# A change to a kernel

A Trainium2 kernel in raw Bass. Each change is traced through the code before it is run; then its result is given, and at the end why.

## The inputs

From the reference program:

~~~python
D_MODEL = 1024
BATCH = 1
SEQ = 1024
DEPTH = 2
DEC_BATCH = 1
DEC_SEQ = 64
PAST_LEN = 512
CHUNK = 64
HEAD_DIM = 64
N_EVEN = (DEPTH + 1) // 2
N_ODD = DEPTH // 2
EPS = 1e-6
ROPE_THETA = 10000.0
A_HEADS = 8
A_KV_HEADS = 2
IDX_HEADS = 8
IDX_DIM = 64
IDX_W_SCALE = (IDX_HEADS * IDX_DIM) ** -0.5
TOPK_MAX = 256
QBLOCK = 128
B_HEADS = 8
B_LEFT_CHUNKS = 8
B_WINDOW = B_LEFT_CHUNKS * CHUNK
B_MAX_REL = 128
C_HEADS = 16
C_KV_HEADS = 2
C_WINDOW = 128
C_LEFT_CHUNKS = C_WINDOW // CHUNK
D_FF = -(-8 * D_MODEL // (3 * 256)) * 256
EVEN_SIZES = (A_HEADS * HEAD_DIM, A_KV_HEADS * HEAD_DIM, A_KV_HEADS * HEAD_DIM,
              IDX_HEADS * IDX_DIM, IDX_DIM, IDX_HEADS,
              B_HEADS * HEAD_DIM, B_HEADS * HEAD_DIM, B_HEADS * HEAD_DIM)
EVEN_IN = (A_HEADS + 2 * A_KV_HEADS + 3 * B_HEADS) * HEAD_DIM + (IDX_HEADS + 1) * IDX_DIM + IDX_HEADS
EVEN_OUT = (A_HEADS + B_HEADS) * HEAD_DIM
ODD_IN = (C_HEADS + 2 * C_KV_HEADS) * HEAD_DIM
~~~

The reference program's inputs, by name, type and shape:

~~~text
x_prompt: float32 [1, 1024, 1024]
x_sample: float32 [1, 64, 1024]
cache_a_k: float32 [1, 1, 512, 2, 64]
cache_a_v: float32 [1, 1, 512, 2, 64]
cache_a_kidx: float32 [1, 1, 512, 64]
cache_b_k: float32 [1, 1, 512, 8, 64]
cache_b_v: float32 [1, 1, 512, 8, 64]
cache_c_k: float32 [1, 1, 128, 2, 64]
cache_c_v: float32 [1, 1, 128, 2, 64]
norm_mix: float32 [2, 1024]
norm_ffn: float32 [2, 1024]
w_in_even: float32 [1, 1024, 2888]
w_out_even: float32 [1, 1024, 1024]
a_q_norm: float32 [1, 64]
a_k_norm: float32 [1, 64]
idx_k_norm: float32 [1, 64]
b_q_norm: float32 [1, 64]
b_k_norm: float32 [1, 64]
b_rel_bias: float32 [1, 8, 257]
w_in_odd: float32 [1, 1024, 1280]
w_out_odd: float32 [1, 1024, 1024]
c_q_norm: float32 [1, 64]
c_k_norm: float32 [1, 64]
c_sinks: float32 [1, 16]
w_ffn_in: float32 [2, 1024, 5632]
w_ffn_out: float32 [2, 2816, 1024]
~~~

## The kernel

This version passes the check below. Parts that the changes do not touch are left out, as marked.

~~~python
from contextlib import ExitStack
import concourse.bass as bass
import numpy as np
from concourse import mybir
F32 = mybir.dt.float32
F32R = mybir.dt.float32r
BF16 = mybir.dt.bfloat16
I32 = mybir.dt.int32
ALU = mybir.AluOpType
ACT = mybir.ActivationFunctionType
AX = mybir.AxisListType
P = 128
# ... lines 13 to 15 left out
HD = 64
SAMPLE, PROMPT, PAST = 64, 1024, 512
NTOK = SAMPLE + PROMPT
TILES = 1 + PROMPT // P
# ... lines 20 to 27 left out
EVEN_GROUPS = [("ikv", 328, 3, 3), ("iq", 512, 0, 8), ("aq", 512, 8, 8),
               ("bq", 512, 8, 0), ("bk", 512, 8, 0), ("bv", 512, 0, 0)]
ODD_GROUPS = [("ckv", 256, 2, 2), ("cq0", 512, 8, 8), ("cq1", 512, 8, 8)]
def tile_cols(t):
    return (0, P) if t == 0 else (SAMPLE + P * (t - 1), SAMPLE + P * t)
def cuts_for(col_end):
    return 1 + max(i for i, (c0, _) in enumerate(CUTS) if c0 < col_end)
TOPK_TILES = [0] + list(range(3, TILES))
def score_width(t):
    return PAST + SAMPLE if t == 0 else P * t
PIECES = []
# ... lines 39 to 45 left out
SCORE_OFF = {}
_o = 0
for _t in TOPK_TILES:
    SCORE_OFF[_t] = _o
    _o += score_width(_t)
SCORE_COLS = _o
TOPK_GROUPS = [[0, 3, 4], [5, 6], [7, 8]]
ITEMS = []
for _g, _tiles in enumerate(TOPK_GROUPS):
    for _b in [-1] + list(range(30, -1, -1)):
        _counts = [("count", _g, _t, _b) for _t in _tiles]
# ... lines 57 to 65 left out
    ITEMS += [("count", _g, _t, -2) for _t in _tiles] + [("left", _g, None, -2)]
# ... lines 67 to 69 left out
MASK_DONE = {x[2]: k + 1 for k, x in enumerate(ITEMS) if x[0] == "mask"}
FIRST_PIECE_UNIT = 12
def pieces_by(u):
    return min(len(PIECES), max(0, (u - FIRST_PIECE_UNIT + 1) * 7 // 2))
class Job:
# ... lines 75 to 82 stand in the diff
            self.blocks = list(range(8, 13)) if t == 0 else list(range(max(0, t - 5), t))
        else:
            self.blocks = [8, 9] if t == 0 else list(range(max(0, t - 2), t))
        self.width = P * len(self.blocks) - (P - SAMPLE if t == 0 else 0)
EVEN_JOBS = [Job(k, t) for k, t in [("A", 1), ("A", 2), ("A", 3), ("A", 4), ("B", 0), ("B", 1), ("A", 0),
# ... lines 88 to 106 stand in the diff
            f, e = self.first[j], self.first[j + 1]
            if job.kind == "C":
                if j + 1 < len(jobs):
# ... lines 110 to 122 stand in the diff
        self.use_no = {u: n for n, u in enumerate(self.uses)}
    def bank_uses(self, j, what):
        job = self.jobs[j]
# ... lines 126 to 134 stand in the diff
def spread_over_units():
    done, out, credit = 0, [], 0
    for u in range(len(EVEN_GROUPS) * TILES):
        _, width, nh, nr = EVEN_GROUPS[u // TILES]
        made = [PIECES[i][3] for i in range(pieces_by(u - 1), pieces_by(u))]
        pe_time = 10 * width + sum(1.7 * w for w in made)
        cols = HD * max(nh, nr) if nh or nr else width
# ... lines 142 to 150 left out
def spread_over_steps(done):
    free, start = [], {}
    for s, (j, i) in enumerate(EVEN_PLAN.steps):
# ... lines 154 to 160 stand in the diff
    for s in range(len(free)):
        credit += free[s] * ratio
        due = max([MASK_DONE[t] for t in TOPK_TILES if start[t] <= s + 1] + [0])
# ... lines 164 to 169 left out
ITEMS_BY_UNIT = spread_over_units()
ITEMS_BY_STEP = spread_over_steps(ITEMS_BY_UNIT[-1])
def band_block(b):
    return (b - 8 if b >= 8 else 5 + b) % 6
def build(nc, a):
    ctx = ExitStack()
    with ctx:
# ... lines 177 to 179 left out
        class Region:
            def __init__(self, *spans):
                self.spans = [list(s) for s in spans]
            def cut(self, name, shape, dt=F32):
                size = (int(np.prod(shape[1:])) * 4 + 31) // 32 * 32
                for s in self.spans:
                    if s[1] - s[0] >= size:
                        t = nc.alloc_sbuf_tensor_at(name, shape, dt, offset=s[0])
                        s[0] += size
                        return t
                raise ValueError(f"no room for {name}: {size} in {self.spans}")
# ... lines 191 to 193 left out
        band_mask = whole.cut("band_mask", [P, 640])
        ident = whole.cut("ident", [P, P])
# ... lines 196 to 208 left out
        neg_max = whole.cut("neg_max", [P, 6, 4])
        row_sum = whole.cut("row_sum", [P, 2, 16])
        row_inv = whole.cut("row_inv", [P, 8])
        raw_max = whole.cut("raw_max", [P, 6, 4])
        sink_e = whole.cut("sink_e", [P, 2, 16])
# ... lines 214 to 223 left out
        act_hi = whole.cut("act_hi", [P, KT, NTOK], F32R)
# ... lines 225 to 232 left out
        xt_at = (top - KT * NTOK * 4) // 64 * 64
# ... lines 234 to 267 left out
        score = xr.cut("score", [P, SCORE_COLS])
        iqT = xr.cut("iqT", [P, len(TOPK_TILES), 4, P])
        hi_4, hi_8, hi_16 = [ring_hi_at + x * slot for x in (4, 8, 16)]
        lo_4, lo_8 = [ring_lo_at + x * slot for x in (4, 8)]
        idx_at = rest_at + 7 * 512 * 4
        count_flags, mask_flags, mask_cum = [], [], []
        for n, (at, at_2) in enumerate(((rest_at + 2048, rest_at + 6144), (raw_at, raw_at + 4096))):
# ... lines 275 to 278 left out
        behind_idx = Region((idx_at, xt_at))
        behind_ring, behind_all = Region((hi_8, hi_16)), Region((lo_8, idx_at))
        stream = Region((xt_at + SCORE_COLS * 4, top))
        eb = {"q_tok": early_hi.cut("q_tok0", [P, 2, 512]), "k_tok": early_hi.cut("k_tok0", [P, 2, 512])}
# ... lines 283 to 292 stand in the diff
        cb = {"q_tok": free_hi.cut("q_tok1", [P, 2, 1024]), "k_tok": free_hi.cut("k_tok1", [P, 2, 128])}
        v_c = free_hi.cut("v_c", [P, 10, 128])
# ... lines 295 to 303 stand in the diff
        def bank(i):
            return s_banks[i // 2][:, 512 * (i % 2):512 * (i % 2) + 512] if i < 4 else banks[i - 4][:, :]
        def sem(name):
            return ctx.enter_context(nc.semaphore(name))
# ... lines 308 to 315 left out
        hi_done = sem("hi_done")
        lo_done = sem("lo_done")
# ... lines 318 to 347 left out
        topk_step = sem("topk_step")
# ... lines 349 to 358 left out
        acache_in, bcache_in, bias_in = sem("acache_in"), sem("bcache_in"), sem("bias_in")
        bias_made = sem("bias_made")
# ... lines 361 to 363 left out
        class AttnSems:
            def __init__(self, n):
                self.qk_mm = sem(f"qk_mm{n}")
                self.logit = sem(f"logit{n}")
                self.mx = sem(f"mx{n}")
                self.prob = sem(f"prob{n}")
                self.pt_mm = sem(f"pt_mm{n}")
                self.pt_out = sem(f"pt_out{n}")
# ... lines 372 to 378 stand in the diff
                self.o_lo = sem(f"o_lo{n}")
        asem = [AttnSems(0), AttnSems(1)]
# ... lines 381 to 386 left out
        groups = (linear_groups(a["w_even"], [g[1] for g in EVEN_GROUPS]) +
                  linear_groups(a["w_out0"], [512, 512]) +
                  linear_groups(a["w_odd"], [g[1] for g in ODD_GROUPS]) +
                  linear_groups(a["w_out1"], [512, 512]))
# ... lines 391 to 556 left out
        def _(sp):
# ... lines 558 to 577 left out
            sp.dma_start(kT_a[:, 1024:1536], a["cache_a_kT"]).then_inc(acache_in, 16)
            sp.dma_start(v_b[:, 0:4, :], a["cache_b_v"]).then_inc(bcache_in, 16)
            wait_group(sp, OUT0 - 1)
            sp.dma_start(kT_b[:, :, 0:4, :], a["cache_b_kT"]).then_inc(bcache_in, 16)
# ... lines 582 to 585 left out
            for h in range(8):
                sp.dma_start(bias[h][:], a["bias"][:, h, :]).then_inc(bias_in, 16)
            for j in range(2, len(EVEN_JOBS)):
                load_job(sp, 0, j)
            sp.wait_ge(topk_step, len(ITEMS))
            group_slices(load_slice, sp, OUT0, range(4, KT))
# ... lines 592 to 598 stand in the diff
            load_xt((0, 1), "A", 6)
            load_xt((2,), "A", 7)
            load_xt((5, 6, 7), "B", 8)
# ... lines 602 to 608 left out
            sp.dma_start(kT_c[:, 8, :], a["cache_c_kT"]).then_inc(ccache_in, 16)
            sp.dma_start(v_c[:, 8, :], a["cache_c_v"]).then_inc(ccache_in, 16)
# ... lines 611 to 673 left out
        def pe_project(pe, layer, n_norm, g0):
            for u, (g, t) in enumerate(UNITS[layer]):
# ... lines 676 to 683 left out
                for k in range(KT):
                    if g == 0:
                        wait_xn(pe, n_norm, 8 * (cuts_for(c1) - 1) + k)
# ... lines 687 to 693 left out
                mm.then_inc(unit_mm, 1)
                if u in (0, 2, 4):
                    pe_token_sums(pe, n_norm, u // 2)
                if layer == 0:
                    if u == 1:
                        pe.wait_ge(const_in, 16 * len(CONSTS))
# ... lines 700 to 729 stand in the diff
            def transposes(use):
                what, j, i = use
                job, n = plan.jobs[j], plan.use_no[use]
# ... lines 733 to 744 stand in the diff
                else:
                    src, cols = b_["k_tok"][:, j % 2, :], range(0, 512 if job.kind == "B" else 128, P)
                for m, c in enumerate(cols):
                    mm = pe.transpose(bank(7)[:, P * m:P * m + P], src[:, c:c + P], ident[:])
                mm.then_inc(s.tr_mm, 1)
            def logits(n):
                j, i = plan.steps[n]
                job = plan.jobs[j]
                if i == 0:
# ... lines 754 to 796 stand in the diff
                pe.wait_ge(piece_relu, len(PIECES))
# ... lines 798 to 817 stand in the diff
                if v >= 4:
                    pe.wait_ge(out_add, 24 * layer + v - 3)
                for k in range(KT):
                    if v in (0, 4):
                        pe.wait_ge(lo_done, first_slice[g0 + m // 4] + k + 1)
                    sl, col = 8 * half_of[g0 + m // 4] + k, P * (m % 4)
                    mm = mm3(pe, bank(v % 4)[:, 0:w], ring_hi[:, sl, col:col + P], ring_lo[:, sl, col:col + P],
                             act_hi[:, k, c0:c0 + w], act_lo[:, k, c0:c0 + w], k == 0, k == KT - 1)
                mm.then_inc(out_mm, 1)
# ... lines 827 to 936 left out
        def act_project(act, layer, g0):
            n_groups = len((EVEN_GROUPS, ODD_GROUPS)[layer])
            for u, (g, t) in enumerate(UNITS[layer]):
# ... lines 940 to 964 left out
                if layer == 0:
# ... lines 966 to 975 left out
                    for i in range(pieces_by(u - 1), pieces_by(u)):
# ... lines 977 to 986 left out
                        act.activation(dst, relu_o[:, i % 2, 0:w], ACT.Copy,
                                       scale=idx_w[:, tt, h:h + 1]).then_inc(piece_w, 1)
            act_store(act, layer, len(UNITS[layer]) - 2)
            act_store(act, layer, len(UNITS[layer]) - 1)
        def act_attention(act, layer):
            plan, s, b_ = plans[layer], asem[layer], (eb, cb)[layer]
            n_steps = len(plan.steps)
            def bank7(use):
# ... lines 995 to 1008 stand in the diff
                    act.activation(b_["qT"][:, j % 2, 512 * i:512 * i + 512], bank(7), ACT.Copy).then_inc(s.qk_out, 1)
                    return
                cols = SAMPLE if job.t == 0 else P
                if job.kind == "B":
                    if job.t >= 2:
                        act.wait_ge(s.qk_mm, plan.first[job_of(plan.jobs, "B", job.t - 2) + 1])
                    dst = kT_b[:, :, band_block(12 if job.t == 0 else job.t - 1), 0:cols]
                    src = bank(7).rearrange("p (a b) -> p a b", a=4)[:, :, 0:cols]
                elif job.kind == "A":
                    b = 12 if job.t == 0 else job.t - 1
                    dst, src = kT_a[:, P * b:P * b + cols], bank(7)[:, 0:cols]
# ... lines 1020 to 1071 stand in the diff
            group_slices(split_hi, act, g0, range(4, KT))
            group_slices(split_hi, act, g0 + 1, range(KT))
# ... lines 1074 to 1079 left out
        def ffn_hi(act, i0, sl, n, k0=0):
            for k in range(k0, k0 + n):
                act.wait_ge(raw_in[k % 4], i0 * 4 + 16 * (k // 4 + 1))
                act.activation(ring_hi[:, sl + k, :], raw[:, k % 4, :], ACT.Copy).then_inc(hi_done, 1)
# ... lines 1084 to 1217 left out
        def gained_lo(eng, n, q):
# ... lines 1219 to 1221 left out
            if n and q % 2 == 0:
                eng.tensor_tensor(act_lo[:, k, c0:c0 + w], n_y[:, q // 2 % 2, 0:w],
                                  act_hi[:, k, c0:c0 + w].bitcast(F32), ALU.subtract).then_inc(xn_lo[0], 1)
# ... lines 1225 to 1228 left out
        def ffn_lo(pool, i0, sl, n, k0=0):
            for k in range(k0, k0 + n):
                pool.wait_ge(hi_done, i0 + (k + 1))
                pool.tensor_tensor(ring_lo[:, sl + k, :], raw[:, k % 4, :],
# ... lines 1233 to 1245 stand in the diff
        def pool_out_project(pool, layer, g0, n_norm):
            group_slices(split_lo, pool, g0, range(4, KT))
# ... lines 1248 to 1398 left out
        def dve_project(dve, layer):
# ... lines 1400 to 1458 left out
            for u in range(n_units):
# ... lines 1460 to 1462 left out
                if u:
                    if layer == 0 and ITEMS_BY_UNIT[u - 1]:
                        dve.wait_ge(topk_step, ITEMS_BY_UNIT[u - 1])
# ... lines 1466 to 1472 left out
            if layer == 0:
                dve.wait_ge(topk_step, ITEMS_BY_UNIT[-1])
            finish(n_units - 1)
        unit_rot2 = sem("unit_rot2")
# ... lines 1477 to 1501 stand in the diff
                    dve.tensor_tensor(L, S, mk, ALU.add).then_inc(s.logit, 1)
                    dve.wait_ge(s.logit, n + 1)
                    dve.tensor_reduce(raw_max[:, n % 6, :], L, AX.X, ALU.max, negate=True).then_inc(s.mx0, 1)
                    dve.wait_ge(s.mx0, n + 1)
                    sk = neg_sinks[:, 4 * i:4 * i + 4]
                    dve.scalar_tensor_tensor(neg_max[:, n % 6, :], raw_max[:, n % 6, :], HD ** -0.5, sk,
                                             ALU.mult, ALU.min).then_inc(s.mx, 1)
# ... lines 1509 to 1539 stand in the diff
                if layer == 0:
                    ins = dve.memset(b_["L"][i][:, 512 + SAMPLE:640], 0.0)
                else:
                    ins = dve.memset(b_["L"][i][:, :].rearrange("p (h x) -> p h x", h=4)[:, :, P + SAMPLE:256], 0.0)
            ins.then_inc(L_clear, 1)
# ... lines 1545 to 1562 stand in the diff
            def add(v):
                c, m = divmod(v, KT)
# ... lines 1565 to 1569 left out
                dve.tensor_tensor(x, x, bank(v % 4)[:, 0:w], ALU.add).then_inc(out_add, 1)
# ... lines 1571 to 1633 left out
def _layout(i):
# ... lines 1635 to 1639 left out
    def cols(a0, heads):
        return np.concatenate([np.arange(a0 + HD * h, a0 + HD * h + HD) for h in heads])
    pair_a, pair_c = [0, 4, 1, 5, 2, 6, 3, 7], [x for h in range(8) for x in (h, h + 8)]
    order = np.concatenate([np.arange(1280, 1344), np.arange(512, 768), np.arange(1344, 1352),
                            np.arange(768, 1280), cols(0, pair_a), np.arange(1352, 2888)])
    def by_rows(m):
        return np.ascontiguousarray(m.reshape(-1, P, m.shape[1]).transpose(1, 0, 2))
# ... lines 1647 to 1654 stand in the diff
    w2 = w2.reshape(2, FGROUPS, 2, P, 2, 512).transpose(0, 1, 3, 2, 4, 5)
    d["w_down"] = np.ascontiguousarray(w2).reshape(2, FGROUPS, P, 4, 512)
# ... lines 1657 to 1660 left out
    inv = (10000.0 ** (-np.arange(32, dtype=np.float64) / 32)).astype(f)
# ... lines 1662 to 1670 left out
    def rows(v):
        return np.ascontiguousarray(np.broadcast_to(np.asarray(v), (P, len(v))))
# ... lines 1673 to 1677 left out
    for n, v in g.items():
        d[f"gain_{n}"] = rows(v)
        if n not in ("bq", "bk"):
            d[f"gainsw_{n}"] = rows(swap(v))
# ... lines 1682 to 1688 stand in the diff
    d["cache_a_kT"] = np.ascontiguousarray(np.asarray(i["cache_a_k"])[0, 0].reshape(PAST, 128).T)
    blocks = lambda m: np.ascontiguousarray(m.reshape(-1, P, m.shape[-1]).transpose(1, 0, 2))
# ... lines 1691 to 1719 left out
~~~

## The check

Each version is built for the chip and then run in the instruction-level simulator with its race detector on. The run must end, and the outputs must be finite and agree with the reference within bounds. A version can fail by a data race, a semaphore race, a deadlock, NaN or inf, wrong values, a read of memory that it has not written, or a refusal by the build. The simulator fills memory that was never written with NaN and refuses most reads of bytes that still belong to an earlier tile. The race detector takes semaphore waits and drains, with what follows from them, as order. Queue order serves between TensorE's matmuls and transposes, except in the row-tile case below; on another engine it does not order a compute instruction's write after an earlier compute instruction's read, whatever the distance. It also counts as data races, when nothing orders them, two engines on one PSUM bank and 32-partition quadrant, reads included; two matmuls from different row tiles of one tiling mode into one bank and quadrant; and two Pool instructions in which different Q7 cores both read or both write the same 16 partitions, the cores being counted from each operand's start partition. A wait on an engine's compute instruction covers its earlier compute instructions. Most reads of SBUF or PSUM bytes last written under another tensor's name are refused, padding included.

## Change 1, to the kernel above

~~~diff
--- before.py
+++ after.py
@@ -75,8 +75,9 @@
     def __init__(self, kind, t):
         self.kind, self.t = kind, t
         self.heads = 16 if kind == "C" else 8
-        self.group = 4 if kind == "C" else 1
+        self.group = 4 if kind == "C" else 2
         self.steps = self.heads // self.group
+        self.og_steps = 2 if kind == "C" else 4
         if kind == "A":
             self.blocks = list(range(8, 13)) if t == 0 else list(range(t))
         elif kind == "B":
@@ -88,19 +89,20 @@
              ("B", 2), ("B", 3), ("A", 5), ("B", 4), ("B", 5), ("B", 6), ("A", 6), ("B", 7), ("B", 8),
              ("A", 7), ("A", 8)]]
 ODD_JOBS = [Job("C", t) for t in range(TILES)]
-TR_LAG, PV_LAG, OUT_LAG = 2, 3, 4
+def step_units(job):
+    return [(x, b) for x in range(job.group) for b in range(len(job.blocks))]
 class Plan:
-    def __init__(self, jobs):
-        self.jobs = jobs
+    def __init__(self, jobs, tr_lag, pv_lag):
+        self.jobs, self.tr_lag, self.pv_lag = jobs, tr_lag, pv_lag
+        self.tail = pv_lag + 3
         self.steps = [(j, i) for j, job in enumerate(jobs) for i in range(job.steps)]
         self.first = [sum(x.steps for x in jobs[:j]) for j in range(len(jobs) + 1)]
         self.pt_groups = []
         for j, i in self.steps:
-            job = jobs[j]
-            units = [(g, b) for g in range(job.group) for b in range(len(job.blocks))]
+            units = step_units(jobs[j])
             self.pt_groups.append([units[k:k + 4] for k in range(0, len(units), 4)])
         self.pt_base = [sum(len(g) for g in self.pt_groups[:s]) for s in range(len(self.steps) + 1)]
-        self.early = {s: [] for s in range(-1, len(self.steps) + OUT_LAG + 1)}
+        self.early = {s: [] for s in range(-1, len(self.steps) + self.tail)}
         self.late = {s: [] for s in self.early}
         self.early[-1] = self.bank_uses(0, "q") + self.bank_uses(0, "k")
         for j, job in enumerate(jobs):
@@ -110,13 +112,13 @@
                     self.early[f] += [("q", j + 1, 0)]
                     self.early[f + 1] += [("q", j + 1, 1)]
                     self.early[f + 2] += [("k", j + 1, 0)]
-                self.late[e + 1] += [("o", j, 0)]
-                self.late[e + 3] += [("o", j, 1)]
-            else:
-                if j + 1 < len(jobs):
-                    self.early[f + 4] += [("q", j + 1, 0)]
-                    self.early[f + 5] += [("k", j + 1, 0)]
-                self.late[e + 3] += [("o", j, 0)]
+            elif j + 1 < len(jobs):
+                self.early[f + 2] += [("q", j + 1, 0)]
+                self.early[f + 3] += [("k", j + 1, 0)]
+            for i in range(job.steps // job.og_steps):
+                self.late[f + (i + 1) * job.og_steps - 1 + pv_lag] += [("o", j, i)]
+        self.groups = [(j, i) for j, job in enumerate(jobs) for i in range(job.steps // job.og_steps)]
+        self.group_no = {x: n for n, x in enumerate(self.groups)}
         self.uses = []
         for s in self.early:
             self.uses += self.early[s] + self.late[s]
@@ -126,9 +128,16 @@
         if what == "k":
             return [("k", j, 0)]
         return [(what, j, i) for i in range(2 if job.kind == "C" else 1)]
+    def last_step(self, g):
+        j, i = self.groups[g]
+        return self.first[j] + (i + 1) * self.jobs[j].og_steps - 1
+    def groups_of(self, j):
+        return sum(1 for x in self.groups if x[0] <= j)
+    def probs_moved(self, n, x):
+        return self.pt_base[n] + 1 + max(k for k, g in enumerate(self.pt_groups[n]) if any(u[0] == x for u in g))
     def count(self, kinds, use):
         return sum(1 for u in self.uses[:self.use_no[use] + 1] if u[0] in kinds)
-EVEN_PLAN, ODD_PLAN = Plan(EVEN_JOBS), Plan(ODD_JOBS)
+EVEN_PLAN, ODD_PLAN = Plan(EVEN_JOBS, 1, 2), Plan(ODD_JOBS, 2, 3)
 def item_cost(k):
     what, _, t, _ = ITEMS[k]
     return 170 + (score_width(t) if t is not None else 0)
@@ -154,7 +163,7 @@
         job = EVEN_PLAN.jobs[j]
         if job.kind == "A" and i == 0:
             start[job.t] = s
-        free.append(max(530 * len(job.blocks), 2000) - 1.1 * job.width - 250)
+        free.append(max(680 * len(job.blocks), 2500) - 2.2 * job.width - 500)
     last = min(start[t] for t in TOPK_GROUPS[-1]) - 1
     todo = sum(item_cost(k) for k in range(done, len(ITEMS)))
     ratio, credit, out = todo / sum(free[:last]), 0, []
@@ -283,10 +292,10 @@
         v_a = early_lo.cut("v_a", [P, 13, 128])
         eb["qT"] = behind_idx.cut("qT0", [P, 2, 512])
         kT_a = behind_idx.cut("kT_a", [P, 1600])
-        eb["o_tok"] = [behind_idx.cut(f"o_tok0_{i}", [P, 512]) for i in range(2)]
+        eb["inv"], eb["y"] = behind_idx.cut("inv0", [P, 8, HD]), behind_idx.cut("y0", [P, 512])
         kT_b = behind_ring.cut("kT_b", [P, 4, 6, P])
         eb["L"] = [r.cut(f"L0_{i}", [P, 1024]) for i, r in enumerate((behind_idx, behind_ring, behind_all))]
-        eb["PT"] = behind_all.cut("PT0", [P, 2, 1024])
+        eb["PT"] = behind_all.cut("PT0", [P, 2048])
         v_b = stream.cut("v_b", [P, 6, 512])
         bias = [(behind_all if h < 7 else stream).cut(f"bias{h}", [P, 640]) for h in range(8)]
         free_hi, free_lo = Region((hi_8, hi_16)), Region((lo_8, rest_at))
@@ -295,9 +304,9 @@
         c_mask = free_hi.cut("c_mask", [P, 256])
         cb["qT"] = free_lo.cut("qT1", [P, 2, 1024])
         kT_c = free_lo.cut("kT_c", [P, 10, P])
-        cb["PT"] = Region((hi_4, hi_8)).cut("PT1", [P, 2, 1024])
+        cb["PT"] = Region((hi_4, hi_8)).cut("PT1", [P, 2048])
         slots_lo, behind_p = Region((lo_4, lo_8)), Region((idx_at, xt_at))
-        cb["o_tok"] = [slots_lo.cut(f"o_tok1_{i}", [P, 1024]) for i in range(2)]
+        cb["inv"], cb["y"] = slots_lo.cut("inv1", [P, 8, HD]), slots_lo.cut("y1", [P, 512])
         cb["L"] = [behind_p.cut(f"L1_{i}", [P, 1024]) for i in range(3)]
         banks = [ctx.enter_context(nc.psum_tensor(f"bank{i}", [P, 512], F32)) for i in (4, 5, 6, 7)]
         s_banks = [ctx.enter_context(nc.psum_tensor(f"s_banks{i}", [P, 1024], F32)) for i in range(2)]
@@ -372,7 +381,8 @@
                 self.pv_mm = sem(f"pv_mm{n}")
                 self.o_copy = sem(f"o_copy{n}")
                 self.inv = sem(f"inv{n}")
-                self.o_made = sem(f"o_made{n}")
+                self.inv_wide = sem(f"inv_wide{n}")
+                self.o_scaled = sem(f"o_scaled{n}")
                 self.tr_mm = sem(f"tr_mm{n}")
                 self.qk_out = sem(f"qk_out{n}")
                 self.o_hi = sem(f"o_hi{n}")
@@ -592,7 +602,7 @@
             pl, s = EVEN_PLAN, asem[0]
             def load_xt(tiles, kind, t):
                 end = pl.first[job_of(EVEN_JOBS, kind, t) + 1]
-                sp.wait_ge(s.logit, end)
+                sp.wait_ge(s.logit, 2 * end)
                 sp.wait_ge(s.pv_mm, end)
                 for i in tiles:
                     sp.dma_start(xT[:, i, :], a["xT"][i]).then_inc(xt_in[i // 2], 16)
@@ -700,30 +710,49 @@
                     pe_index_transpose(pe, u)
                     for i in range(pieces_by(u - 1), pieces_by(u)):
                         pe_piece(pe, i)
-        def key_ops(layer, job, head, b):
+        def key_runs(job):
+            runs = []
+            for b, blk in enumerate(job.blocks):
+                rows = SAMPLE if job.t == 0 and b == len(job.blocks) - 1 else P
+                joins = b % 4 and (job.kind != "B" or band_block(blk) == band_block(job.blocks[b - 1]) + 1)
+                if joins:
+                    runs[-1][2] += rows
+                else:
+                    runs.append([b, P * b, rows])
+            return runs
+        def keys_of(job, pair, half, b, width):
+            r, blk = slice(64 * half, 64 * half + 64), job.blocks[b]
+            if job.kind == "A":
+                return kT_a[r, P * blk:P * blk + width]
+            if job.kind == "B":
+                flat = kT_b[r, pair, :, :].rearrange("p s k -> p (s k)")
+                return flat[:, P * band_block(blk):P * band_block(blk) + width]
+            flat = kT_c[r, :, :].rearrange("p s k -> p (s k)")
+            return flat[:, P * blk:P * blk + width]
+        def values_of(job, pair, half, b):
             blk = job.blocks[b]
-            last_sample = job.t == 0 and b == len(job.blocks) - 1
-            rows = SAMPLE if last_sample else P
+            rows = SAMPLE if job.t == 0 and b == len(job.blocks) - 1 else P
             if job.kind == "A":
-                r = 64 * (head // 4)
-                return kT_a[r:r + 64, P * blk:P * blk + rows], v_a[0:rows, blk, :], rows
+                return v_a[0:rows, blk, 64 * half:64 * half + 64], rows
             if job.kind == "B":
-                r, sl = 64 * (head % 2), band_block(blk)
-                return kT_b[r:r + 64, head // 2, sl, 0:rows], v_b[0:rows, sl, P * (head // 2):P * (head // 2) + P], rows
-            r = 64 * (head // 8)
-            return kT_c[r:r + 64, blk, 0:rows], v_c[0:rows, blk, :], rows
-        def q_pair(job, head):
-            if job.kind == "A":
-                return head % 4, head // 4
-            if job.kind == "B":
-                return head // 2, head % 2
-            return head % 8, head // 8
-        def value_half(job, head):
-            return {"A": head // 4, "B": head % 2, "C": head // 8}[job.kind]
-        def step_heads(job, i):
-            return list(range(job.group * i, job.group * i + job.group))
-        def stride_of(job):
-            return 256 if job.kind == "C" else 0
+                c = P * pair + 64 * half
+                return v_b[0:rows, band_block(blk), c:c + 64], rows
+            return v_c[0:rows, blk, 64 * half:64 * half + 64], rows
+        def pairs_of(job, i):
+            if job.kind == "C":
+                return [(2 * i + m, 2 * (i % 2) + m, (m, 2 + m)) for m in range(2)]
+            return [(i, i, (0, 1))]
+        def logits_of(job, n, x):
+            if job.kind == "C":
+                return s_banks[n % 2][:, 256 * x:256 * x + 256]
+            return s_banks[x]
+        def probs_of(job, n, x, b):
+            if job.kind == "C":
+                c = 256 * x + P * b
+                return cb["L"][n % 3][:, c:c + P]
+            return eb["L"][(2 * n + x) % 3][:, P * b:P * b + P]
+        def pt_at(job, n, unit):
+            return (1024 * (n % 2) if job.kind == "C" else 0) + P * unit
         def pe_attention(pe, layer):
             plan, s, b_ = plans[layer], asem[layer], (eb, cb)[layer]
             n_steps = len(plan.steps)
@@ -733,12 +762,12 @@
                 if n:
                     before = plan.uses[n - 1]
                     if before[0] == "o":
-                        pe.wait_ge(s.o_lo, plan.count("o", before))
+                        pe.wait_ge(s.o_scaled, plan.count("o", before))
                     else:
                         pe.wait_ge(s.qk_out, plan.count("qk", before))
                 if what == "o":
-                    pe.wait_ge(s.o_made, plan.count("o", use))
-                    src, cols = b_["o_tok"][j % 2][:, :], range(512 * i, 512 * i + 512, P)
+                    pe.wait_ge(s.inv_wide, plan.count("o", use))
+                    src, cols = b_["inv"][:, :, :].rearrange("p h d -> p (h d)"), range(0, 512, P)
                 elif what == "q":
                     wait_job_in(pe, layer, j)
                     src, cols = b_["q_tok"][:, j % 2, :], range(512 * i, 512 * i + 512, P)
@@ -754,43 +783,49 @@
                     pe.wait_ge(s.qk_out, plan.count("qk", ("k", j, 0)))
                 if i == 0 and job.t == 0:
                     pe.wait_ge(*{"A": (acache_in, 32), "B": (bcache_in, 32), "C": (ccache_in, 48)}[job.kind])
-                if n >= 2:
-                    pe.wait_ge(s.logit, n - 1)
-                for x, head in enumerate(step_heads(job, i)):
-                    pair, half = q_pair(job, head)
-                    q = b_["qT"][64 * half:64 * half + 64, j % 2, P * pair:P * pair + P]
-                    for b in range(len(job.blocks)):
-                        kT, _, rows = key_ops(layer, job, head, b)
-                        c = stride_of(job) * x + P * b
-                        mm = pe.matmul(s_banks[n % 2][:, c:c + rows], q, kT, start=True, stop=True)
+                if job.kind == "C":
+                    if n >= 2:
+                        pe.wait_ge(s.logit, n - 1)
+                elif n:
+                    pe.wait_ge(s.logit, 2 * n)
+                for pair, _, heads_ in pairs_of(job, i):
+                    for b, c, width in key_runs(job):
+                        for half in range(2):
+                            q = b_["qT"][64 * half:64 * half + 64, j % 2, P * pair:P * pair + P]
+                            out = logits_of(job, n, heads_[half])[:, c:c + width]
+                            mm = pe.matmul(out, q, keys_of(job, pair, half, b, width), start=True, stop=True)
                 mm.then_inc(s.qk_mm, 1)
             def transpose_probs(n):
                 j, i = plan.steps[n]
                 job = plan.jobs[j]
-                pe.wait_ge(s.prob, n + 1)
                 for x, group in enumerate(plan.pt_groups[n]):
                     no = plan.pt_base[n] + x
+                    if job.kind == "C":
+                        pe.wait_ge(s.prob, n + 1)
+                    else:
+                        pe.wait_ge(s.prob, 2 * n + 1 + group[-1][0])
                     if no >= 2:
                         pe.wait_ge(s.pt_out, no - 1)
-                    for m, (g, b) in enumerate(group):
-                        c = stride_of(job) * g + P * b
-                        mm = pe.transpose(bank(4 + no % 2)[:, P * m:P * m + P], b_["L"][n % 3][:, c:c + P], ident[:])
+                    for m, (h, b) in enumerate(group):
+                        mm = pe.transpose(bank(4 + no % 2)[:, P * m:P * m + P], probs_of(job, n, h, b), ident[:])
                     mm.then_inc(s.pt_mm, 1)
             def times_values(n):
                 j, i = plan.steps[n]
                 job = plan.jobs[j]
+                g = plan.group_no[(j, i // job.og_steps)]
                 pe.wait_ge(s.pt_out, plan.pt_base[n + 1])
                 if i == 0:
                     wait_job_in(pe, layer, j)
-                if n:
-                    pe.wait_ge(s.o_copy, n)
+                if i % job.og_steps == 0 and g:
+                    pe.wait_ge(s.o_copy, g)
                 nb = len(job.blocks)
-                for x, head in enumerate(step_heads(job, i)):
+                for pair, place, heads_ in pairs_of(job, i):
                     for b in range(nb):
-                        _, v, rows = key_ops(layer, job, head, b)
-                        c = P * (x * nb + b)
-                        mm = pe.matmul(bank(6)[:, P * x:P * x + P], b_["PT"][0:rows, n % 2, c:c + P], v,
-                                       start=(b == 0), stop=(b == nb - 1))
+                        for half in range(2):
+                            v, rows = values_of(job, pair, half, b)
+                            c = pt_at(job, n, heads_[half] * nb + b)
+                            mm = pe.matmul(bank(6)[64 * half:64 * half + 64, P * place:P * place + P], v,
+                                           b_["PT"][0:rows, c:c + P], start=(b == 0), stop=(b == nb - 1))
                 mm.then_inc(s.pv_mm, 1)
             pe.wait_ge(unit_read, UBASE[layer] + len(UNITS[layer]))
             if layer == 0:
@@ -798,20 +833,20 @@
                 pe.wait_ge(ixt_out, ixt_no(2 * TILES))
             for use in plan.early[-1]:
                 transposes(use)
-            for n in range(n_steps + OUT_LAG + 1):
+            for n in range(n_steps + plan.tail):
                 if n < n_steps:
                     logits(n)
+                if 0 <= n - plan.pv_lag < n_steps:
+                    times_values(n - plan.pv_lag)
                 for use in plan.early[n]:
                     transposes(use)
-                if 0 <= n - TR_LAG < n_steps:
-                    transpose_probs(n - TR_LAG)
-                if 0 <= n - PV_LAG < n_steps:
-                    times_values(n - PV_LAG)
+                if 0 <= n - plan.tr_lag < n_steps:
+                    transpose_probs(n - plan.tr_lag)
                 for use in plan.late[n]:
                     transposes(use)
         def pe_out_project(pe, layer, g0, n_norm):
             plan, s = plans[layer], asem[layer]
-            pe.wait_ge(s.o_lo, plan.count("o", plan.uses[-1]))
+            pe.wait_ge(s.o_lo, len(plan.groups))
             for v in range(24):
                 c, m = divmod(v, KT)
                 c0, w = CUTS[c]
@@ -995,14 +1030,6 @@
                 what, j, i = use
                 job, n = plan.jobs[j], plan.use_no[use]
                 act.wait_ge(s.tr_mm, n + 1)
-                if what == "o":
-                    c0, c1 = tile_cols(job.t)
-                    if job.t == 0:
-                        c1 = SAMPLE
-                    k0 = 4 if job.kind == "B" else 4 * i
-                    src = bank(7).rearrange("p (a b) -> p a b", a=4)[:, :, 0:c1 - c0]
-                    act.activation(act_hi[:, k0:k0 + 4, c0:c1], src, ACT.Copy).then_inc(s.o_hi, 1)
-                    return
                 if what == "q":
                     if j >= 2:
                         act.wait_ge(s.qk_mm, plan.first[j - 1])
@@ -1020,52 +1047,66 @@
                 else:
                     dst, src = kT_c[:, 9 if job.t == 0 else job.t - 1, 0:cols], bank(7)[:, 0:cols]
                 act.activation(dst, src, ACT.Copy).then_inc(s.qk_out, 1)
+            def copy_out(g):
+                act.wait_ge(s.pv_mm, plan.last_step(g) + 1)
+                if g:
+                    act.wait_ge(s.o_lo, g)
+                act.activation(b_["y"][:, :], bank(6), ACT.Copy).then_inc(s.o_copy, 1)
+            def out_hi(g):
+                j, i = plan.groups[g]
+                job = plan.jobs[j]
+                c0, c1 = tile_cols(job.t)
+                if job.t == 0:
+                    c1 = SAMPLE
+                k0 = 4 if job.kind == "B" else 4 * i
+                act.wait_ge(s.o_scaled, g + 1)
+                src = b_["y"][:, :].rearrange("p (a b) -> p a b", a=4)[:, :, 0:c1 - c0]
+                act.activation(act_hi[:, k0:k0 + 4, c0:c1], src, ACT.Copy).then_inc(s.o_hi, 1)
+            def exps(n):
+                j, i = plan.steps[n]
+                job, w = plan.jobs[j], plan.jobs[j].width
+                if i == 0 and j >= 2:
+                    act.wait_ge(s.inv, plan.groups_of(j - 2) * (2 if job.kind == "C" else 1))
+                if job.kind == "C":
+                    act.wait_ge(s.mx, 2 * n + 2)
+                    for x in range(4):
+                        L = b_["L"][n % 3][:, 256 * x:256 * x + w]
+                        at = 4 * i + 2 * (x % 2) + x // 2
+                        act.activation(L, L, ACT.Exp, bias=neg_max[:, n % 6, x:x + 1], scale=HD ** -0.5,
+                                       accum_out=row_sum[:, j % 2, at:at + 1])
+                    sinks = sink_e[:, j % 2, 4 * i:4 * i + 4].rearrange("p (m h) -> p h m", h=2)
+                    act.activation(sinks, raw_max[:, n % 6, :].rearrange("p (h m) -> p h m", h=2),
+                                   ACT.Exp).then_inc(s.prob, 1)
+                    return
+                for x in range(2):
+                    act.wait_ge(s.logit, 2 * n + x + 1)
+                    L = b_["L"][(2 * n + x) % 3][:, 0:w]
+                    act.activation(L, L, ACT.Exp, bias=neg_max[:, n % 6, x:x + 1], scale=-1.0,
+                                   accum_out=row_sum[:, j % 2, 2 * i + x:2 * i + x + 1]).then_inc(s.prob, 1)
+            def probs_out(m):
+                job = plan.jobs[plan.steps[m][0]]
+                for x, group in enumerate(plan.pt_groups[m]):
+                    no = plan.pt_base[m] + x
+                    act.wait_ge(s.pt_mm, no + 1)
+                    if x == 0:
+                        free = m - 1 if job.kind == "C" else m
+                        if free > 0:
+                            act.wait_ge(s.pv_mm, free)
+                    w, c = P * len(group), pt_at(job, m, 4 * x)
+                    act.activation(b_["PT"][:, c:c + w], bank(4 + no % 2)[:, 0:w], ACT.Copy).then_inc(s.pt_out, 1)
             for use in plan.early[-1]:
                 bank7(use)
-            for n in range(n_steps + OUT_LAG + 1):
-                if 0 <= n - OUT_LAG < n_steps:
-                    m = n - OUT_LAG
-                    j, i = plan.steps[m]
-                    cols = 64 * plan.jobs[j].group
-                    act.wait_ge(s.pv_mm, m + 1)
-                    if i == 0 and j >= 2:
-                        act.wait_ge(s.tr_mm, plan.use_no[plan.bank_uses(j - 2, "o")[-1]] + 1)
-                    heads_ = step_heads(plan.jobs[j], i)
-                    half = value_half(plan.jobs[j], heads_[0])
-                    src = bank(6)[:, 0:2 * cols].rearrange("p (h d) -> p h d", d=P)[:, :, HD * half:HD * half + HD]
-                    dst = b_["o_tok"][j % 2][:, cols * i:cols * i + cols].rearrange("p (h d) -> p h d", d=HD)
-                    act.activation(dst, src, ACT.Copy).then_inc(s.o_copy, 1)
+            for n in range(n_steps + plan.tail):
                 for use in plan.early[n]:
                     bank7(use)
-                if 0 <= n - TR_LAG < n_steps:
-                    m = n - TR_LAG
-                    for x, group in enumerate(plan.pt_groups[m]):
-                        no = plan.pt_base[m] + x
-                        act.wait_ge(s.pt_mm, no + 1)
-                        if x == 0 and m >= 2:
-                            act.wait_ge(s.pv_mm, m - 1)
-                        w = P * len(group)
-                        act.activation(b_["PT"][:, m % 2, 512 * x:512 * x + w], bank(4 + no % 2)[:, 0:w],
-                                       ACT.Copy).then_inc(s.pt_out, 1)
+                if n and plan.late[n - 1]:
+                    out_hi(plan.group_no[plan.late[n - 1][0][1:]])
+                if 0 <= n - plan.tr_lag < n_steps:
+                    probs_out(n - plan.tr_lag)
                 for use in plan.late[n]:
-                    bank7(use)
+                    copy_out(plan.group_no[use[1:]])
                 if n < n_steps:
-                    j, i = plan.steps[n]
-                    job, w = plan.jobs[j], plan.jobs[j].width
-                    if i == 0 and j >= 2:
-                        act.wait_ge(s.o_made, plan.count("o", plan.bank_uses(j - 2, "o")[-1]))
-                    if job.kind == "C":
-                        act.wait_ge(s.mx, 2 * n + 2)
-                        for x in range(4):
-                            L = b_["L"][n % 3][:, 256 * x:256 * x + w]
-                            act.activation(L, L, ACT.Exp, bias=neg_max[:, n % 6, x:x + 1], scale=HD ** -0.5,
-                                           accum_out=row_sum[:, j % 2, 4 * i + x:4 * i + x + 1])
-                        act.activation(sink_e[:, j % 2, 4 * i:4 * i + 4], raw_max[:, n % 6, :], ACT.Exp).then_inc(s.prob, 1)
-                    else:
-                        act.wait_ge(s.logit, n + 1)
-                        L = b_["L"][n % 3][:, 0:w]
-                        act.activation(L, L, ACT.Exp, bias=neg_max[:, n % 6, 0:1], scale=-1.0,
-                                       accum_out=row_sum[:, j % 2, i:i + 1]).then_inc(s.prob, 1)
+                    exps(n)
         def act_out_project(act, layer, g0, n_norm):
             pl, s = plans[layer], asem[layer]
             act.wait_ge(s.pv_mm, len(pl.steps))
@@ -1233,13 +1274,12 @@
                                    ring_hi[:, sl + k, :].bitcast(F32), ALU.subtract).then_inc(lo_done, 1)
         def pool_attention(pool, layer):
             plan, s, b_ = plans[layer], asem[layer], (eb, cb)[layer]
-            for no, (_, j, i) in enumerate([use for use in plan.uses if use[0] == "o"]):
-                job = plan.jobs[j]
-                pool.wait_ge(s.inv, (2 if job.kind == "C" else 1) * (no + 1))
-                pool.wait_ge(s.o_copy, plan.first[j] + (i + 1) * job.steps // (2 if job.kind == "C" else 1))
-                out = b_["o_tok"][j % 2][:, 512 * i:512 * i + 512].rearrange("p (h d) -> p h d", h=8)
+            for g, (j, i) in enumerate(plan.groups):
+                pool.wait_ge(s.inv, (2 if plan.jobs[j].kind == "C" else 1) * (g + 1))
+                if g:
+                    pool.wait_ge(s.tr_mm, plan.use_no[("o",) + plan.groups[g - 1]] + 1)
                 inv = row_inv[:].rearrange("p (h o) -> p h o", o=1).to_broadcast([P, 8, HD])
-                pool.tensor_tensor(out, out, inv, ALU.mult).then_inc(s.o_made, 1)
+                pool.tensor_copy(b_["inv"][:, :, :], inv).then_inc(s.inv_wide, 1)
         def pool_norm_rstd(pool, n, c):
             pool.wait_ge(var_made, 3 * (n // 2) + c + 1)
             pool.tensor_tensor(cut_rstd[:], cut_var[:], neg_half[:, 0:3], ALU.pow).then_inc(rstd_made, 1)
@@ -1477,25 +1517,30 @@
         def dve_attention(dve, layer):
             plan, s, b_ = plans[layer], asem[layer], (eb, cb)[layer]
             n_steps = len(plan.steps)
-            def invert_sums(use):
-                _, j, i = use
-                job, no = plan.jobs[j], plan.count("o", use)
-                dve.wait_ge(s.o_copy, plan.first[j] + (i + 1) * job.steps // (2 if job.kind == "C" else 1))
+            def invert_sums(g):
+                j, i = plan.groups[g]
+                job, e = plan.jobs[j], plan.last_step(g)
+                dve.wait_ge(s.prob, e + 1 if job.kind == "C" else 2 * e + 2)
                 rs = row_sum[:, j % 2, 8 * i:8 * i + 8]
                 if job.kind == "C":
                     dve.tensor_tensor(rs, rs, sink_e[:, j % 2, 8 * i:8 * i + 8], ALU.add).then_inc(s.inv, 1)
-                    dve.wait_ge(s.inv, 2 * no - 1)
-                if no > 1:
-                    dve.wait_ge(s.o_made, no - 1)
+                    dve.wait_ge(s.inv, 2 * g + 1)
+                if g:
+                    dve.wait_ge(s.inv_wide, g)
                 dve.reciprocal(row_inv[:], rs).then_inc(s.inv, 1)
+            def scale_out(g):
+                dve.wait_ge(s.o_copy, g + 1)
+                dve.wait_ge(s.tr_mm, plan.use_no[("o",) + plan.groups[g]] + 1)
+                y = b_["y"][:, :]
+                dve.tensor_tensor(y, y, bank(7), ALU.mult).then_inc(s.o_scaled, 1)
             def mask_logits(n):
                 j, i = plan.steps[n]
                 job, w = plan.jobs[j], plan.jobs[j].width
                 dve.wait_ge(s.qk_mm, n + 1)
-                if n >= 3:
-                    dve.wait_ge(s.pt_mm, plan.pt_base[n - 2])
                 first_col = 0 if job.t == 0 else (256 if job.kind == "C" else 640) - w
                 if job.kind == "C":
+                    if n >= 3:
+                        dve.wait_ge(s.pt_mm, plan.pt_base[n - 2])
                     L = b_["L"][n % 3][:, :].rearrange("p (h x) -> p h x", h=4)[:, :, 0:w]
                     S = s_banks[n % 2][:, :].rearrange("p (h x) -> p h x", h=4)[:, :, 0:w]
                     mk = c_mask[:, first_col:first_col + w].rearrange("p (o x) -> p o x", o=1).to_broadcast([P, 4, w])
@@ -1509,31 +1554,36 @@
                     dve.wait_ge(s.mx, 2 * n + 1)
                     dve.tensor_tensor(raw_max[:, n % 6, :], neg_max[:, n % 6, :], sk, ALU.subtract).then_inc(s.mx, 1)
                     return
-                if job.kind == "B":
-                    if job.t == 0:
-                        if i == 0:
-                            dve.wait_ge(bias_in, 16 * 8)
-                        dve.scalar_tensor_tensor(bias[i][:, :], bias[i][:, :], HD ** 0.5, band_mask[:], ALU.mult,
-                                                 ALU.add).then_inc(bias_made, 1)
-                        dve.wait_ge(bias_made, i + 1)
-                    add = bias[i][:, first_col:first_col + w]
-                elif job.t in (1, 2):
-                    add = band_mask[:, first_col:first_col + w]
-                else:
-                    if i == 0:
-                        dve.wait_ge(topk_step, MASK_DONE[job.t])
-                    add = score[:, SCORE_OFF[job.t]:SCORE_OFF[job.t] + w]
-                dve.tensor_tensor_reduce(b_["L"][n % 3][:, 0:w], s_banks[n % 2][:, 0:w], add, -HD ** -0.5, 3e38,
-                                         ALU.add, ALU.min, neg_max[:, n % 6, 0:1]).then_inc(s.logit, 1)
-            def out_lo(use):
-                _, j, i = use
+                for x in range(2):
+                    head = 2 * i + x
+                    if job.kind == "B":
+                        if job.t == 0:
+                            if head == 0:
+                                dve.wait_ge(bias_in, 16 * 8)
+                            dve.scalar_tensor_tensor(bias[head][:, :], bias[head][:, :], HD ** 0.5, band_mask[:], ALU.mult,
+                                                     ALU.add).then_inc(bias_made, 1)
+                            dve.wait_ge(bias_made, head + 1)
+                        add = bias[head][:, first_col:first_col + w]
+                    elif job.t in (1, 2):
+                        add = band_mask[:, first_col:first_col + w]
+                    else:
+                        if head == 0:
+                            dve.wait_ge(topk_step, MASK_DONE[job.t])
+                        add = score[:, SCORE_OFF[job.t]:SCORE_OFF[job.t] + w]
+                    m = 2 * n + x
+                    if m >= 3:
+                        dve.wait_ge(s.pt_mm, plan.probs_moved((m - 3) // 2, (m - 3) % 2))
+                    dve.tensor_tensor_reduce(b_["L"][m % 3][:, 0:w], s_banks[x][:, 0:w], add, -HD ** -0.5, 3e38,
+                                             ALU.add, ALU.min, neg_max[:, n % 6, x:x + 1]).then_inc(s.logit, 1)
+            def out_lo(g):
+                j, i = plan.groups[g]
                 job = plan.jobs[j]
-                dve.wait_ge(s.o_hi, plan.count("o", use))
+                dve.wait_ge(s.o_hi, g + 1)
                 c0, c1 = tile_cols(job.t)
                 if job.t == 0:
                     c1 = SAMPLE
                 k0 = 4 if job.kind == "B" else 4 * i
-                src = bank(7).rearrange("p (a b) -> p a b", a=4)[:, :, 0:c1 - c0]
+                src = b_["y"][:, :].rearrange("p (a b) -> p a b", a=4)[:, :, 0:c1 - c0]
                 dve.tensor_tensor(act_lo[:, k0:k0 + 4, c0:c1], src, act_hi[:, k0:k0 + 4, c0:c1].bitcast(F32),
                                   ALU.subtract).then_inc(s.o_lo, 1)
             for i in range(3):
@@ -1545,18 +1595,19 @@
             dve.wait_ge(L_clear, layer + 1)
             if layer:
                 dve.wait_ge(ccache_in, 48)
-            for n in range(n_steps + OUT_LAG + 1):
-                for use in plan.late[n]:
-                    invert_sums(use)
+            for n in range(n_steps + plan.tail):
                 if n < n_steps:
                     mask_logits(n)
-                items = []
+                if n + 1 in plan.late:
+                    for use in plan.late[n + 1]:
+                        invert_sums(plan.group_no[use[1:]])
+                for use in plan.late[n]:
+                    scale_out(plan.group_no[use[1:]])
                 if layer == 0 and n < n_steps:
-                    items = list(range(ITEMS_BY_STEP[n - 1] if n else ITEMS_BY_UNIT[-1], ITEMS_BY_STEP[n]))
-                for k in items:
-                    topk_item(dve, k, 1)
-                for use in plan.late[n]:
-                    out_lo(use)
+                    for k in range(ITEMS_BY_STEP[n - 1] if n else ITEMS_BY_UNIT[-1], ITEMS_BY_STEP[n]):
+                        topk_item(dve, k, 1)
+                if n and plan.late[n - 1]:
+                    out_lo(plan.group_no[plan.late[n - 1][0][1:]])
         L_clear = sem("L_clear")
         asem[1].mx0 = sem("raw_mx")
         def dve_out_project(dve, layer, n_norm):
@@ -1647,8 +1698,9 @@
     d["w_even"] = by_rows(w[:, order])
     wo = np.asarray(i["w_in_odd"])[0]
     d["w_odd"] = by_rows(wo[:, np.concatenate([np.arange(1024, 1280), cols(0, pair_c)])])
-    d["w_out0"] = by_rows(np.asarray(i["w_out_even"])[0])
-    d["w_out1"] = by_rows(np.asarray(i["w_out_odd"])[0])
+    out_rows = np.concatenate([cols(0, pair_a), np.arange(512, 1024)])
+    d["w_out0"] = by_rows(np.asarray(i["w_out_even"])[0][out_rows])
+    d["w_out1"] = by_rows(np.asarray(i["w_out_odd"])[0][cols(0, pair_c)])
     w1, w2 = np.asarray(i["w_ffn_in"]), np.asarray(i["w_ffn_out"])
     w1 = w1.reshape(2, KT, P, 2, FGROUPS, 256).transpose(0, 4, 2, 1, 3, 5)
     d["w_up"] = np.ascontiguousarray(w1).reshape(2, FGROUPS, P, KT, 512)
@@ -1682,7 +1734,8 @@
     nm, nf = np.asarray(i["norm_mix"]), np.asarray(i["norm_ffn"])
     ng = np.stack([nm[0], nf[0], nm[1], nf[1]]).reshape(4, KT, P)
     d["norm_gain"] = np.ascontiguousarray(ng.transpose(2, 0, 1))
-    d["sinks"] = rows(np.asarray(i["c_sinks"])[0])
+    sink_heads = [2 * s + x % 2 + 8 * (x // 2) for s in range(4) for x in range(4)]
+    d["sinks"] = rows(np.asarray(i["c_sinks"])[0][sink_heads])
     rel = np.clip(np.arange(640)[None, :] - 512 - np.arange(P)[:, None], -128, 128) + 128
     d["bias"] = np.ascontiguousarray(np.asarray(i["b_rel_bias"])[0][:, rel].transpose(1, 0, 2))
     d["cache_a_kidxT"] = np.ascontiguousarray(np.asarray(i["cache_a_kidx"])[0, 0].T)
~~~

### Trace

1. Hunks in order.
   - `Job`: A/B take 2 heads a step, giving 4 steps; `og_steps` is 4 (C: 2).
   - `Plan`: lags are (1,2) even and (2,3) odd, `tail = pv_lag + 3`; there is one "o" use per output group, plus helpers.
   - Step costs are retuned.
   - SBUF: `o_tok` is replaced by `inv` and `y`; `PT` is flattened.
   - Semaphores: `inv_wide` and `o_scaled` replace `o_made`. `load_xt` waits for `2 * end`.
   - PE: wide key runs, values stationary into bank 6, and `inv` transposed into bank 7.
   - ACT: `copy_out`, `out_hi`, `exps`, `probs_out`.
   - Pool: only broadcasts `row_inv`.
   - DVE: `invert_sums`, `scale_out`, per-head masks, and `out_lo` from `y`.
   - Host: output weight rows and sinks are permuted.

2. Space. `inv0` is 8*64*4 = 2048 B and `y0` is 2048 B, together the 4096 B of the two old `o_tok0`. `inv1` and `y1` take 4096 B where 8192 B stood. `PT` stays 8192 B. Nothing grows.

3. Do key runs cross a bank or a ring wrap? A, t=8: runs (0,512) and (512,512). A, t=0: keys 1024..1536, then 1536..1600, within 1600 columns. B, t=5: slots 5,0,1,2,3 give runs at columns 0 (128), 128 (384) and 512 (128). C, t=0: width 192. All stay inside a bank and inside the tensor.

4. Do two row tiles meet in one bank? Half 0 has K rows 0..63 and half 1 has rows 64..127. In A/B they write `s_banks[0]` and `s_banks[1]`. In C, `heads_` (m, 2+m) sends half 0 to columns 0..511 and half 1 to 512..1023, which are different banks. In bank 6 the value matmuls all start at row 0. Row tiles stay apart.

5. Do the `start` flags in bank 6 destroy sums? The Trainium skill's PSUM page says `first_mm` clears bits of the bank for the written quadrants only, and leaves the data. Half 0 writes partitions 0..63 and half 1 writes 64..127, so their interleaving is safe. Each pair finishes all its blocks before the next pair starts.

6. Head order. A/B sums sit at `2*i+x`, matching place i and half x. In C, `at = 4*i + 2*(x%2) + x//2`, so for i=1, x=2 it is 5: place 2, half 1. The sink view writes index 2m+h from 2h+m, the same mapping. `sink_heads` for s=1, x=2 is 10, the partner of head 2 in `pair_c`. The `w_out0` and `w_out1` rows follow `pair_a` and `pair_c`. Values agree.

7. L ring, A/B. Mask m=3 waits `probs_moved(0,0)`; m=4 waits `probs_moved(0,1)`. At step n, m=2n+1 needs transposes of step n-1 head 0, which PE issues in iteration n after `logits(n)`. `logits(n+1)` waits for `logit` 2n+2 only afterwards. Transpose groups wait for `prob` `2n+1+group[-1][0]`, covering both heads of a mixed group. No cycle.

8. PT. A, t=8 has 16 units, 2048 columns, single-buffered; `probs_out(m)` waits for `pv_mm` m. PE runs `times_values(n-2)` before `transpose_probs(n-1)`, so that count is reachable. C alternates 1024-column halves and waits for m-1. Both close.

9. Bank 7 and normalisation. For the first even group e=3, late is 5. DVE inverts in iteration 4 after `prob` 8, Pool raises `inv_wide` to 1, PE transposes in iteration 5, DVE scales after `o_copy` 1 and `tr_mm`, ACT runs `out_hi` in 6, and DVE `out_lo` follows. The next bank 7 use waits for `o_scaled`. `row_inv` is protected by `inv_wide >= g`, and `inv` by the previous group's `tr_mm`. Bank 6 reopens after `o_copy` g. C groups are 2 steps apart; `copy_out(g)` waits for `o_lo` g, raised in the preceding DVE iteration. No circular wait.

10. Last trips, odd plan: 9 jobs of 4 steps are 36 steps, with 18 groups. The last late is 35+3 = 38, `out_hi(17)` and `out_lo(17)` run in iteration 39, and the range ends at 41. The counts complete.

11. Who reuses the bytes of `y1` after group 17? `slots_lo = Region((lo_4, lo_8))` holds `inv1` first and `y1` 2048 B later. A ring slice is 512 fp32 columns, 2048 B, so `y1` is slot 5 of `ring_lo`. The output projection indexes `8 * half_of[...] + k`. The deferred `range(4, KT)` of the first output group matches the region kept free of weights during attention, slots 4..7 of half 0. Slots 8..15 go to the following group, split in full afterwards. Thus Pool's `split_lo` for k=5 writes over `y1`.

12. What orders that write behind the last reader? The last reader is DVE in `out_lo(17)`: `src = b_["y"]...`, after `o_hi` 18, raising `o_lo` to 18. ACT, after `out_hi(17)`, has no further `copy_out`, hence no wait for `o_lo` 18. `act_out_project` waits only for `s.pv_mm`, then goes to `split_hi`. Pool's last attention wait is for `tr_mm` of group 16, and `pool_out_project` starts directly with `split_lo`. A wait on ACT's high split would cover `out_hi(17)` but not DVE's read, which itself depends on `out_hi(17)`. PE waits for all of `o_lo`, but only before its own output matmuls, so Pool inherits nothing from that.

13. Did removed code give the order? Formerly `o_tok1` was last read by PE's transpose, and ACT's `bank7` waited for `tr_mm` before it split weights. `out_lo` then read bank 7, not the ring area. Moving the operand to `y` created a DVE reader of slot 5 outside that chain. `inv1` in slot 4 remains covered, through `tr_mm`, `scale_out`, `o_scaled` and `out_hi`.

14. The bodies of `split_hi` and `split_lo` are left out and unchanged. A wait there on this layer's `o_lo` could close the gap; no printed line shows one.

15. Forecast. Arithmetic, layout and progress hold. The fault found is the unordered pair at the end of odd attention: DVE reading `y1` in `out_lo(17)` and Pool writing `ring_lo` slot 5. A detector based on waits reports it whatever the timing. The remaining doubt is the unseen split helpers.

Verdict before the run: it fails with a data race (chance of passing: 30 in 100).

### Result

The version failed with a data race.

~~~text
RaceCondition: Single-core race (core 0)
WRITE(ring_lo_93) without proper synchronization with prior op READ(y1_150) which is DVE instruction #2135, but this WRITE is only synchronized with DVE instructions through #2134.
Prior Instruction I-20823 : DVE TensorTensor wait:S[o_hi1]>=18 out=[dt.float32r@act_lo_90_set+5312:[[8704, 128], [1088, 4], [1, 128]]] in=[dt.float32@y1_150_set:[[512, 128], [1, 512]], dt.float32@act_hi_89_set+5312:[[8704, 128], [1088, 4], [1, 128]]] op=AluOpType.subtract  update:S[o_lo1]++1
Current Instruction I-16644 :  PL TensorTensor wait:S[hi_done]>=226 out=[dt.float32r@ring_lo_93_set+2560:[[8192, 128], [1, 512]]] in=[dt.float32@raw_91_set+512:[[2048, 128], [1, 512]], dt.float32@ring_hi_92_set+2560:[[8192, 128], [1, 512]]] op=AluOpType.subtract  update:S[lo_done]++1
~~~

## Trying a fix

Steps 11 and 12 found this: `y1_150` read by DVE #2135, `o_hi1` >= 18, is `out_lo(17)`; Pool's write at `ring_lo_93_set+2560` is slot 5, its `hi_done` >= 226 covering DVE only to #2134. Pool must wait for `o_lo` 18 before its deferred splits.

~~~diff
--- before.py
+++ after.py
@@ -1285,4 +1285,5 @@
             pool.tensor_tensor(cut_rstd[:], cut_var[:], neg_half[:, 0:3], ALU.pow).then_inc(rstd_made, 1)
         def pool_out_project(pool, layer, g0, n_norm):
+            pool.wait_ge(asem[layer].o_lo, len(plans[layer].groups))
             group_slices(split_lo, pool, g0, range(4, KT))
             group_slices(split_lo, pool, g0 + 1, range(KT))
~~~

The last increment of `o_lo` comes with the DVE read of `y1`, so the wait puts every deferred Pool split behind it. `out_lo` of the last group needs only `o_hi`, hence work that ACT issues before its output projection, and Pool has already raised every `inv_wide`; no cycle appears. The even layer gets the same reachable wait. The space totals stay as they are. A second overlap that the first race hid remains the risk. Chance of passing: 88 in 100.

The patched version passed the check.

The run confirms that the wait orders the reported read before Pool's write and that no other fault shows in the check; the patched version was not run on a chip. It cures the fault and keeps the whole change. It gives up overlap of the last `out_lo` with Pool's other deferred splits, and in the even layer, where `y0` lies in `behind_idx`, this fault did not need the wait. `act_out_project` could hold it instead, before its high splits, which would put ACT's splits behind that read too; this was not run.

## Why change 1 failed

The rule is that bytes may pass to a new owner only once every read of them by the old owner is ordered before the new owner's write; here the read left out was on another engine. It comes from the message and the check. Before the change these slots held `o_tok1`, whose last readers were PE's transposes, and ACT waited for those before it split weights. The Trainium skill's big-picture page calls unsynchronised access to the same memory a real hazard, so a chip could compute wrong `act_lo` values.

The trace in hindsight. Steps 11 to 13 decided it and hold: the slot, the group count and the missing wait match the message. The slot assignment in step 11 leaned partly on the left-out `half_of` and split code; the message confirms it. The doubt in step 14 is settled too: whatever the left-out helpers wait for, the reported write was not ordered after the read. The patched version adds only a Pool wait and passes, which supports steps 4 to 10 on counts and progress in the simulator. No second fault showed.

To carry over. When a change gives an overlaid buffer a new last reader on another engine, follow the waits from that final read to the first write by the next owner of the bytes, especially after the last loop trip, where the per-iteration wait on that reader no longer comes.
